# A change to a kernel

A Trainium2 kernel in Tile for eight cores. Each change is traced through the code before it is run; then its result is given, and at the end why.

## The inputs

From the reference program:

~~~python
D_MODEL = 2048
BATCH = 1
SEQ = 256
DEPTH = 1
D_MIX = D_MODEL
A_HEADS = 4
A_HEAD_DIM = 128
A_VDIM = 2 * A_HEAD_DIM
A_WIDTH = A_HEADS * A_VDIM
Q_BLOCK = 128
M_HEADS = 4
M_QK_DIM = 128
M_VDIM = 256
M_WIDTH = M_HEADS * M_VDIM
M_CHUNK = 128
CONV_K = 4
GATE_CAP = 15.0
D_FF = 256 * ((8 * D_MODEL // 3 + 255) // 256)
EPS = 1e-6
SPLIT_SIZES = [
    A_HEADS * 2 * A_HEAD_DIM,
    A_HEADS * 2 * A_HEAD_DIM,
    A_WIDTH,
    M_HEADS * M_QK_DIM,
    M_HEADS * M_QK_DIM,
    M_WIDTH,
    M_WIDTH,
    M_HEADS,
    M_HEADS,
]
N_IN = sum(SPLIT_SIZES)
kernel_name = 'hymba_style_diffattn_mlstm_macaron'
_drawn_inputs = setup_float32
def setup_float32(seed: int = 0) -> dict:
    key = jax.random.key(0)
    ks = jax.random.split(key, 24)
    f32 = jnp.float32
    def nrm(k, shape, scale):
        return jax.random.normal(k, shape, f32) * scale
    def gain(k, shape):
        return 1.0 + 0.02 * jax.random.normal(k, shape, f32)
    f_bias = jnp.linspace(3.0, 6.0, M_HEADS, dtype=f32)[None, :] + nrm(ks[13], (DEPTH, M_HEADS), 0.1)
    return {
        'x': nrm(ks[0], (BATCH, SEQ, D_MODEL), 1.0),
        'ffn1_norm': gain(ks[1], (DEPTH, D_MODEL)),
        'ffn1_w_gate': nrm(ks[2], (DEPTH, D_MODEL, D_FF), D_MODEL ** -0.5),
        'ffn1_w_up': nrm(ks[3], (DEPTH, D_MODEL, D_FF), D_MODEL ** -0.5),
        'ffn1_w_down': nrm(ks[4], (DEPTH, D_FF, D_MODEL), D_FF ** -0.5),
        'mix_norm': gain(ks[5], (DEPTH, D_MODEL)),
        'w_in': nrm(ks[6], (DEPTH, D_MODEL, N_IN), D_MODEL ** -0.5),
        'lam_q1': nrm(ks[7], (DEPTH, A_HEAD_DIM), 0.1),
        'lam_k1': nrm(ks[8], (DEPTH, A_HEAD_DIM), 0.1),
        'lam_q2': nrm(ks[9], (DEPTH, A_HEAD_DIM), 0.1),
        'lam_k2': nrm(ks[10], (DEPTH, A_HEAD_DIM), 0.1),
        'attn_head_norm': gain(ks[11], (DEPTH, A_HEADS, A_VDIM)),
        'conv_w': nrm(ks[12], (DEPTH, CONV_K, 1, 2 * M_HEADS * M_QK_DIM), CONV_K ** -0.5),
        'conv_b': nrm(ks[14], (DEPTH, 2 * M_HEADS * M_QK_DIM), 0.01),
        'b_igate': nrm(ks[15], (DEPTH, M_HEADS), 0.1),
        'b_fgate': f_bias,
        'mlstm_head_norm': gain(ks[16], (DEPTH, M_HEADS, M_VDIM)),
        'w_out': nrm(ks[17], (DEPTH, D_MIX, D_MODEL), D_MIX ** -0.5),
        'ffn2_norm': gain(ks[18], (DEPTH, D_MODEL)),
        'ffn2_w_gate': nrm(ks[19], (DEPTH, D_MODEL, D_FF), D_MODEL ** -0.5),
        'ffn2_w_up': nrm(ks[20], (DEPTH, D_MODEL, D_FF), D_MODEL ** -0.5),
        'ffn2_w_down': nrm(ks[21], (DEPTH, D_FF, D_MODEL), D_FF ** -0.5),
        'final_norm': gain(ks[22], (D_MODEL,)),
    }
def setup_float32(seed=0):
    import zlib
    import numpy as np
    out = dict(_drawn_inputs(seed))
    spreads = {}
    factors = {'ffn1_norm': 5.133,
     'mix_norm': 2.869,
     'lam_k1': 3.802,
     'lam_q2': 3.709,
     'attn_head_norm': 142.518,
     'conv_b': 64.0,
     'b_igate': 200.0,
     'mlstm_head_norm': 188.994,
     'ffn2_norm': 28.343,
     'final_norm': 22.564}
    for name, (base, spread) in spreads.items():
        noise = np.random.default_rng([zlib.crc32(name.encode()), seed]).standard_normal(out[name].shape)
        drawn = base * np.exp(spread * noise) if base else spread * noise
        out[name] = __import__('jax').numpy.asarray(drawn.astype(out[name].dtype))
    for name, factor in factors.items():
        out[name] = (out[name] * factor).astype(out[name].dtype)
    return out
def setup_inputs():
    return {k: jnp.asarray(v).astype(jnp.bfloat16) for k, v in setup_float32(0).items()}
~~~

## The kernel

This version passes the check below. Parts that the changes do not touch are left out, as marked.

~~~python
import numpy as np
import concourse.bass as bass
from concourse import mybir
BF = mybir.dt.bfloat16
F32 = mybir.dt.float32
F16 = mybir.dt.float16
AF = mybir.ActivationFunctionType
OP = mybir.AluOpType
AX = mybir.AxisListType
ALL8 = ("core_a", "core_b", "hbm")
HEAD = ("core_b", "hbm")
def input_shard_spec():
    return {
        "ffn1_w_gate": (None, None, ALL8),
        "ffn1_w_up": (None, None, ALL8),
        "ffn1_w_down": (None, ALL8, None),
        "mix_norm": (None, ALL8),
        "ffn2_norm": (None, ALL8),
        "final_norm": (ALL8,),
        "w_out": (None, None, ALL8),
        "ffn2_w_gate": (None, None, ALL8),
        "ffn2_w_up": (None, None, ALL8),
# ... lines 23 to 26 left out
def kernel(tc, ins, outs):
    nc = tc.nc
    PE, V, S, P = nc.tensor, nc.vector, nc.scalar, nc.gpsimd
    out = outs[0]
    EPS = 1e-6
    D = 2048
    NEG = -1.0e30
    SC = 128.0 ** -0.5
    LAM_INIT = 0.2
    HSC = 1.0 / 16
    XSC = 1.0 / 16
    SYNC_DEP = mybir.DependencyInfo(mybir.DependencyClass.Sync, mybir.DependencyReason.DATA)
    table = np.zeros((8, 128, 12), np.float32)
# ... lines 40 to 50 left out
    ):
        def acc(shape, dt=F32):
            return accp.tile(shape, dt, name="acc", tag="acc")
        def mx(shape, dt=F32):
            return mxp.tile(shape, dt, name="mx", tag="mx")
        ET = mybir.EngineType
# ... lines 57 to 59 left out
        def wload(dst, src, depth=3):
            d = nc.sync.dma_start(out=dst, in_=src)
            if len(stream) >= depth:
                tc.add_manual_dep(d.ins, stream[-depth].ins.name, SYNC_DEP, reason="pace")
            stream.append(d)
            return d
        def table(n):
            S.add_instruction(mybir.InstLoadActFuncSet(name=nc.get_next_instruction_name(), act_func_set_id=n, ins=[], outs=[]))
        LNEXP, SILU = 6, 18
        stgA = one.tile([16, 128], BF, name="stgA")
        nc.scalar.dma_start(out=stgA[:], in_=ins["ffn1_norm"][0].rearrange("(k i) -> k i", i=128))
        table(LNEXP)
        xin = [one.tile([128, D], BF, name="xin%d" % a, tag="xa%d" % a) for a in range(2)]
        xsrc = ins["x"][0].rearrange("(a p) c -> p a c", p=128)
        def xload(cq):
            for a in range(2):
                nc.sync.dma_start(
                    out=xin[a][:, cq * 512:(cq + 1) * 512],
                    in_=xsrc[:, a, cq * 512:(cq + 1) * 512])
# ... lines 79 to 83 left out
        def gu_tiles():
            return (one.tile([128, 16, 2, 256], BF, name="WA", tag="WA"),
                    one.tile([128, 16, 2, 448], BF, name="WB", tag="WB"))
        def load_a(WA, ga, ua, k0, k1, n, depth=8):
            for k in range(k0, k1, n):
                for i, src in enumerate((ga, ua)):
                    yield wload(WA[:, k:k + n, i, :], src[:, k:k + n, 0:256], depth)
        def load_b(WB, ga, ua, n=4, depth=3):
            for k in range(0, 16, n):
                for i, src in enumerate((ga, ua)):
                    yield wload(WB[:, k:k + n, i, :], src[:, k:k + n, 256:704], depth)
# ... lines 95 to 106 left out
        wd1 = one.tile([128, 6, D], BF, name="wd1", tag="wd")
# ... lines 108 to 112 left out
        xown = one.tile([128, 2, 256], BF, name="xown")
        nc.sync.dma_start(out=xown[:], in_=xsrc[:, :, bass.ds(pid * 256, 256)])
        flags = one.tile([128, 12], F32, name="flags")
        nc.sync.dma_start(out=flags[:], in_=flag_dram[bass.ds(pid, 1), :, :].rearrange("o p c -> p (o c)"))
        wi = ins["w_in"][0].rearrange("(k p) c -> p k c", p=128)
        WT = one.tile([128, 16, 512], BF, name="WT")
        WV = one.tile([128, 16, 264], BF, name="WV")
# ... lines 120 to 126 left out
        wm = one.tile([128, 128], BF, name="wm")
        V.memset(wm[:], 1.0)
        identb = one.tile([128, 128], BF, name="identb")
        identf = one.tile([128, 128], F32, name="identf")
        tri = one.tile([128, 128], F32, name="tri")
        maskT = one.tile([128, 128], F32, name="maskT")
        maskN = one.tile([128, 128], BF, name="maskN")
        def sel(t, init, op, fill, cm, st):
            P.memset(t[:], init)
            P.affine_select(out=t[:], in_=t[:], compare_op=op, fill=fill, base=0,
                            pattern=[[st, 128]], channel_multiplier=cm)
# ... lines 138 to 142 left out
        onesf = one.tile([128, 128], F32, name="onesf")
        V.memset(onesf[:], 1.0)
        onesb = one.tile([128, 1], BF, name="onesb")
        V.memset(onesb[:], 1.0)
        negbig = one.tile([128, 128], F32, name="negbig")
        V.memset(negbig[:], NEG)
        epst = one.tile([128, 1], F32, name="epst")
        V.memset(epst[:], EPS)
        m15 = one.tile([128, 1], F32, name="m15")
        V.memset(m15[:], -15.0)
        epsx = one.tile([128, 1], F32, name="epsx")
        V.memset(epsx[:], EPS * XSC * XSC)
        stgB = one.tile([18, 128], BF, name="stgB")
# ... lines 156 to 164 left out
        lamr = one.tile([1, 4, 128], BF, name="lamr")
        for i, n in enumerate(("lam_q1", "lam_q2", "lam_k1", "lam_k2")):
            P.dma_start(out=lamr[:, i, :], in_=ins[n][:, :])
        gbr = one.tile([1, 8], BF, name="gbr")
        P.dma_start(out=gbr[:, 0:4], in_=ins["b_igate"][:, :])
        P.dma_start(out=gbr[:, 4:8], in_=ins["b_fgate"][:, :])
        gfr = one.tile([1, 256], BF, name="gfr")
        P.dma_start(out=gfr[:], in_=ins["final_norm"].rearrange("(o c) -> o c", o=1))
        PB = [one.tile([128, 8, 256], F16, name="PB%d" % a, tag="xa%d" % a) for a in range(2)]
        RB = [one.tile([128, 8, 256], F16, name="RB%d" % a) for a in range(2)]
        XS = [[one.tile([128, 256], BF if s else F16, name="XS%d%d" % (s, a)) for a in range(2)] for s in range(2)]
        XG0 = [one.tile([128, 8, 256], F16, name="XG0%d" % a) for a in range(2)]
        XF = [one.tile([128, 8, 258], BF, name="XF%d" % a) for a in range(2)]
        XG = [[t[:] for t in XG0], [t[:, :, 0:256] for t in XF]]
        SS = [[one.tile([1, 128], F32, name="SS%d%d" % (s, a)) for a in range(2)] for s in range(2)]
        SG = [[one.tile([8, 128], F32, name="SG%d%d" % (s, a)) for a in range(2)] for s in range(2)]
        YS = [one.tile([128, 256], BF, name="YS%d" % a) for a in range(2)]
        YG = [t[:].bitcast(BF) for t in RB]
        HS = [[one.tile([128, 256], BF, name="HS%d%d" % (a, g)) for g in range(2)]
              + [one.tile([128, 128], BF, name="HS%d2" % a), one.tile([64, 128], BF, name="HS%d3" % a)] for a in range(2)]
        HG = [[XG0[a][:].bitcast(BF), RB[a][:].bitcast(BF), one.tile([128, 8, 128], BF, name="HG%d2" % a)[:],
               one.tile([128, 9, 128], BF, name="HG%d3" % a)[:]]
              for a in range(2)]
        FS = [[one.tile([128, 128], BF, name="FSA%d" % a), one.tile([128, 65], F32, name="FSB%d" % a)] for a in range(2)]
        FG = XF
        shared = [t[:] for t in (*RB, *XG0, *XF, *SG[0], *SG[1])] + [HG[a][g] for a in range(2) for g in (2, 3)]
        with tc.collective(replica_groups=[list(range(8))], shared_outs=shared, sems=32) as cc:
            sem_iter = iter(cc.sems)
            def gather(dst, src, pat="R p f -> S p R f", whole=None, kind="repeat"):
                s = next(sem_iter)
                n = cc.remote_dma_broadcast_einops(dst, src, remote_sem=s, **{kind: pat})
                cc.wait_inc(s, n, acquire=[whole if whole is not None else dst])
            def warm(n, w=256, rhs=None):
                for _ in range(n):
                    pw = mx([128, w])
                    mm = PE.matmul(pw[:], lhsT=wm[:], rhs=rhs if rhs is not None else WV[:, 0, 0:256], start=True, stop=True)
                return mm
            warm(30, 128, wm[:])
            pA = mx([128, 16], BF)
            PE.transpose(pA[:, :], stgA[:], identb[0:16, 0:16])
            g1 = one.tile([128, 16], F32, name="g1")
            V.tensor_copy(g1[:], pA[:])
            xT = one.tile([128, 16, 256], F16, name="xT", tag="xT")
            def transposes(kg):
                pt = mx([128, 2, 256], BF)
                for kk in range(2):
                    for a in range(2):
                        k = kg * 2 + kk
                        PE.transpose(pt[:, kk, a * 128:(a + 1) * 128], xin[a][:, k * 128:(k + 1) * 128], identb[:])
                V.tensor_tensor(out=xT[:, kg * 2, :], in0=pt[:, 0, :], in1=g1[:, kg * 2:kg * 2 + 1].to_broadcast([128, 256]), op=OP.mult)
                S.activation(xT[:, kg * 2 + 1, :], pt[:, 1, :], AF.Identity, scale=g1[:, kg * 2 + 1:kg * 2 + 2])
            Rb1 = one.tile([128, 256], F32, name="Rb1")
            ss4 = one.tile([128, 2, 4], F32, name="ss4")
            def square(q):
                for a in range(2):
                    junk = wrk.tile([128, 512], BF, name="junk", tag="E1", bufs=1)
                    S.activation(junk[:], xin[a][:, q * 512:(q + 1) * 512], AF.Square, accum_out=ss4[:, a, q:q + 1])
            def x_stats():
                ssx = one.tile([128, 2], F32, name="ssx")
                V.reduce_sum(ssx[:], ss4[:], axis=AX.X)
                lnx = one.tile([128, 2], F32, name="lnx")
                S.activation(lnx[:], ssx[:], AF.Ln, scale=1.0 / D, bias=epst[:])
                rx = one.tile([128, 2], F32, name="rx")
                S.activation(rx[:], lnx[:], AF.Exp, scale=-0.5)
                table(SILU)
                dgs = []
                for a in range(2):
                    dg = wrk.tile([128, 128], F32, name="dg", tag="dg")
# ... lines 233 to 235 left out
            def x_rows(dgs):
                pr = acc([128, 256])
                for a, dg in enumerate(dgs):
                    PE.matmul(pr[:, a * 128:(a + 1) * 128], lhsT=onesf[:], rhs=dg[:], start=True, stop=True)
                V.tensor_copy(Rb1[:], pr[:])
            def silu_mul(hdst, pg, pu, R, shape, tagx, sc=1.0):
                gp = wrk.tile(shape, F32, name="gp", tag="gp" + tagx)
                V.tensor_tensor(out=gp[:], in0=pg, in1=R, op=OP.mult)
                e = wrk.tile(shape, F32, name="e", tag="e" + tagx)
                S.activation(e[:], gp[:], AF.Silu)
                gu = wrk.tile(shape, F32, name="gu", tag="gp" + tagx)
                V.scalar_tensor_tensor(out=gu[:], in0=pu, scalar=sc, in1=R, op0=OP.mult, op1=OP.mult)
                V.tensor_tensor(out=hdst, in0=gu[:], in1=e[:], op=OP.mult)
            hT = one.tile([128, 6, 256], F16, name="hT")
            V.memset(hT[64:128, 5, :], 0.0)
            def gu_mm(pt, W, c0, k, xk, f0=0, n=256):
                for i in range(2):
                    PE.matmul(pt[:, i, f0:f0 + n], lhsT=W[:, k, i, c0:c0 + 128], rhs=xk,
                              start=(k == 0 and i == 0), stop=(k == 15), skip_group_check=True)
            def ffn1_evac(j, pt):
                silu_mul(hT[:, j, :], pt[:, 0, :], pt[:, 1, :], Rb1[:], [128, 256], "", HSC)
            pts = [acc([128, 2, 256]) for _ in range(2)]
            def first_tiles(k0, k1):
                for k in range(k0, k1):
                    for j in range(2):
                        gu_mm(pts[j], WA1, j * 128, k, xT[:, k, :])
# ... lines 262 to 281 left out
            first_tiles(14, 16)
            p2, p5 = mx([128, 2, 256]), mx([128, 256])
            def half_tile(k0, k1):
                for k in range(k0, k1):
                    for i in range(2):
                        PE.matmul(p5[i * 64:(i + 1) * 64, :], lhsT=WB1[:, k, i, 384:448], rhs=xT[:, k, :],
                                  start=(k == 0), stop=(k == 15), skip_group_check=True)
            def tile_b(j, pt, k0, k1):
                for k in range(k0, k1):
                    gu_mm(pt, WB1, (j - 2) * 128, k, xT[:, k, :])
            mm34 = [None]
            def tiles34(pt, a, ks, js=(3, 4)):
                ta = slice(a * 128, (a + 1) * 128)
                for j in js:
                    for k in ks:
                        for i in range(2):
                            mm34[0] = PE.matmul(pt[:, 2 * (j - 3) + i, :], lhsT=WB1[:, k, i, (j - 2) * 128:(j - 1) * 128], rhs=xT[:, k, ta],
                                      start=(k == 0 and i == 0 and j == 3), stop=(k == 15), skip_group_check=True)
            def evac34(pt, a):
                ta = slice(a * 128, (a + 1) * 128)
                for j in (3, 4):
                    silu_mul(hT[:, j, ta], pt[:, 2 * (j - 3), :], pt[:, 2 * (j - 3) + 1, :], Rb1[:, ta], [128, 128], "h", HSC)
            p34 = mx([128, 4, 128])
            p34b = mx([128, 4, 128])
            def chunk(c):
                tile_b(2, p2, 2 * c, 2 * c + 2)
                tiles34(p34, 0, range(2 * c, 2 * c + 2))
# ... lines 309 to 315 left out
            chunk(3)
            pB = acc([128, 18], BF)
            PE.transpose(pB[:], stgB[:], identb[0:18, 0:18])
            pb = one.tile([128, 18], F32, name="pb")
            V.tensor_copy(pb[:], pB[:])
            rowf = one.tile([1, 10], F32, name="rowf")
            lamp = one.tile([1, 2, 128], F32, name="lamp")
# ... lines 323 to 326 left out
            dgw = one.tile([128, 8, 128], BF, name="dgw")
            for i in range(8):
                P.tensor_scalar(out=dgw[:, i, :], in0=identf[:], scalar1=pb[:, 8 + i:9 + i], scalar2=None, op0=OP.mult)
            onesr = one.tile([1, 128], BF, name="onesr")
# ... lines 331 to 333 left out
            half_tile(4, 12)
            pbc = acc([128, 10])
            PE.matmul(pbc[:], lhsT=onesf[0:1, :], rhs=rowf[:], start=True, stop=True)
            bc = one.tile([128, 10], F32, name="bc")
            V.tensor_copy(bc[:], pbc[:])
            pgf = acc([128, 256])
            PE.matmul(pgf[:], lhsT=onesr[:], rhs=gfr[:], start=True, stop=True)
            gfb = one.tile([128, 256], F32, name="gfb")
            S.copy(gfb[:], pgf[:])
            chunk(6)
            chunk(7)
            ffn1_evac(2, p2)
            evac34(p34, 0)
            pds = [acc([128, 4, 128]) for _ in range(4)]
            def down0(j, first, last):
                for d in range(16):
                    PE.matmul(pds[d // 4][:, d % 4, :], lhsT=wd1[:, j, d * 128:(d + 1) * 128], rhs=hT[:, j, 0:128],
                              start=(first and d % 4 == 0), stop=last, skip_group_check=True)
            def put_part(a, q, pd):
                dst = PB[a][:, q * 2:q * 2 + 2, :].rearrange("p s f -> p (s f)")
                if q % 2 == 0:
                    V.tensor_copy(dst, pd[:].rearrange("p i f -> p (i f)"))
                else:
                    S.copy(dst, pd[:].rearrange("p i f -> p (i f)"))
            down0(0, True, False)
            half_tile(12, 16)
# ... lines 360 to 365 left out
            yA = one.tile([128, 2], F32, name="yA")
            V.tensor_scalar(out=yA[:], in0=pb[:, 4:6], scalar1=flags[:, 0:1], scalar2=1.0 - LAM_INIT, op0=OP.mult, op1=OP.mult)
            yB = one.tile([128, 2], F32, name="yB")
            V.tensor_scalar(out=yB[:], in0=pb[:, 6:8], scalar1=flags[:, 1:2], scalar2=None, op0=OP.mult)
            bgate = one.tile([128, 2], F32, name="bgate")
            bg8 = one.tile([128, 8], F32, name="bg8")
# ... lines 372 to 376 left out
            down0(4, False, True)
            for q, pd in enumerate(pds):
                put_part(0, q, pd)
            gather(RB[0][:], PB[0][:], "R p S f -> S p R f", kind="rearrange")
            wo = one.tile([128, 16, 256], BF, name="wo", tag="xT")
            wos = ins["w_out"][0].rearrange("(k p) c -> p k c", p=128)
            WA2, WB2 = gu_tiles()
            wd2 = one.tile([128, 44, 256], BF, name="wd2", tag="wd")
# ... lines 385 to 402 left out
            def release(n, inst):
                for i in range(n):
                    d = next(loads2, None)
                    if d is not None and i == 0:
                        tc.add_manual_dep(d.ins, inst.ins.name, SYNC_DEP, reason="after exchange")
            next(loads2)
            dmm = [None]
            def down1(q0, pds):
                ta = slice(128, 256)
                for n, js in enumerate(((0, 1, 2, 5), (3, 4))):
                    for q, pd in zip((q0, q0 + 1), pds):
                        for j in js:
# ... lines 415 to 421 left out
                if q0 == 2:
                    gather(RB[1][:], PB[1][:], "R p S f -> S p R f", kind="rearrange")
            def send_x(s, a, i, psrc, scale, gcol):
                ta = slice(a * 128, (a + 1) * 128)
                ci = slice(i * 128, (i + 1) * 128)
                V.scalar_tensor_tensor(out=XR[:, i, ta], in0=psrc, scalar=scale, in1=XR[:, i, ta], op0=OP.mult, op1=OP.add)
                V.tensor_scalar(out=XS[s][a][:, ci], in0=XR[:, i, ta], scalar1=pb[:, gcol + i:gcol + i + 1], scalar2=None, op0=OP.mult)
                gather(XG[s][a][:, :, ci], XS[s][a][:, ci])
            def squares(a):
                sq = wrk.tile([128, 2, 128], BF, name="sq", tag="sq")
                S.activation(sq[:], XR[:, :, a * 128:(a + 1) * 128], AF.Square)
                return sq
            def send_stats(s, a, sq):
                ps = mx([1, 128])
                for i in range(2):
                    PE.matmul(ps[:], lhsT=onesb[:], rhs=sq[:, i, :], start=(i == 0), stop=(i == 1))
                S.copy(SS[s][a][:], ps[:])
                gather(SG[s][a][:], SS[s][a][:], "R o t -> S (R o) t")
            def recv_stats(s, a, nat):
                pr = mx([128, 129])
                PE.matmul(pr[:, 0:128], lhsT=onesf[0:8, :], rhs=SG[s][a][:], start=True, stop=True)
                n = 128
                if nat:
                    PE.matmul(pr[:, 128:129], lhsT=SG[s][a][:], rhs=onesf[0:8, 0:1], start=True, stop=True)
                    n = 129
                ln = wrk.tile([128, 129], F32, name="lnr", tag="lnr")
                q = XSC * XSC if s == 0 else 1.0
                S.activation(ln[:, 0:n], pr[:, 0:n], AF.Ln, scale=q / D, bias=epsx[:] if s == 0 else epst[:])
                Rb = one.tile([128, 129], F32, name="Rb%d%d" % (s, a))
                S.activation(Rb[:, 0:n], ln[:, 0:n], AF.Exp, scale=-0.5)
                return Rb
            def sum1(a):
                for i in range(2):
                    pS = acc([128, 128])
                    for r in range(8):
                        PE.matmul(pS[:], lhsT=identb[:], rhs=RB[a][:, r, i * 128:(i + 1) * 128], start=(r == 0), stop=(r == 7))
                    send_x(0, a, i, pS[:], 0.5 / HSC, 0)
                return squares(a)
            tiles34(p34b, 1, range(6, 13))
            release(3, mm34[-1])
            XR = one.tile([128, 2, 256], F32, name="XR")
            px = mx([128, 2, 256], BF)
            for i in range(2):
                for a in range(2):
                    PE.transpose(px[:, i, a * 128:(a + 1) * 128], xown[:, a, i * 128:(i + 1) * 128], identb[:])
            S.copy(XR[:], px[:])
            tiles34(p34b, 1, range(13, 16))
            evac34(p34b, 1)
            table(LNEXP)
            le = one.tile([128, 2], F32, name="le")
            S.activation(le[:], bc[:, 0:2], AF.Exp)
            nlam = one.tile([128, 1], F32, name="nlam")
            V.tensor_tensor(out=nlam[:], in0=le[:, 1:2], in1=le[:, 0:1], op=OP.subtract)
            V.tensor_scalar(out=nlam[:], in0=nlam[:], scalar1=-LAM_INIT, scalar2=None, op0=OP.add)
            wg8 = wrk.tile([128, 16, 8], F32, name="wg8", tag="E0", bufs=1)
            V.tensor_tensor(out=wg8[:], in0=WV[:, :, 256:264], in1=flags[:, 4:12].unsqueeze(1).to_broadcast([128, 16, 8]), op=OP.mult)
            wg2 = one.tile([128, 16, 2], F32, name="wg2")
            V.reduce_sum(wg2[:], wg8[:].rearrange("p k (i h) -> p k i h", i=2), axis=AX.X)
            V.tensor_copy(WV[:, :, 256:258], wg2[:])
            dn = down1(0, [mx([128, 4, 128]) for _ in range(2)])
            next(dn)
            next(dn)
            sq0 = sum1(0)
            next(dn)
            for _ in dn:
                pass
            dn = down1(2, [acc([128, 4, 128]) for _ in range(2)])
            next(dn)
            next(dn)
            release(3, dmm[0])
            send_stats(0, 0, sq0)
            for _ in dn:
                pass
            T4 = one.tile([128, 4, 259], F16, name="T4")
            V.memset(T4[:, :, 0:3], 0.0)
            Vt = [one.tile([128, 257], F16, name="Vt%d" % a) for a in range(2)]
            for a in range(2):
                V.memset(Vt[a][:, 256:257], 1.0)
            CN = one.tile([128, 257], BF, name="CN")
            m1 = one.tile([128, 1], F32, name="m1")
            Yg = [None, None]
            gates = [None, None]
            def sc1(a, nm, w=1):
                return one.tile([128, w], F32, name="%s_%d" % (nm, a))
            G = [{}, {}]
            KO = list(range(0, 16, 2)) + list(range(1, 16, 2))
            def xk(a, k):
                return XG[0][a][:, k // 2, (k % 2) * 128:(k % 2 + 1) * 128]
            def pv(a, k0, k1):
                if k0 == 0:
                    G[a]["pV"] = acc([128, 258])
                for n in range(k0, k1):
                    k = KO[n]
                    mm = PE.matmul(G[a]["pV"][:], lhsT=xk(a, k), rhs=WV[:, k, 0:258], start=(n == 0), stop=(n == 15))
                return mm
            def rows(a):
                G[a]["Rb"] = recv_stats(0, a, True)
            def gate(a):
                Rb = G[a]["Rb"]
                pV = G[a]["pV"]
                e2 = sc1(a, "e2", 2)
                V.scalar_tensor_tensor(out=e2[:], in0=pV[:, 256:258], scalar=Rb[:, 128:129], in1=bgate[:], op0=OP.mult, op1=OP.add)
                V.tensor_scalar(out=e2[:], in0=e2[:], scalar1=600.0, scalar2=-600.0, op0=OP.min, op1=OP.max)
                S.activation(e2[:], e2[:], AF.Exp, scale=2.0 / 15.0)
                G[a]["e2"] = e2
            def gate_b(a):
                e2, Rb, pV = G[a]["e2"], G[a]["Rb"], G[a]["pV"]
                V.tensor_scalar(out=e2[:], in0=e2[:], scalar1=1.0, scalar2=None, op0=OP.add)
                V.reciprocal(e2[:], e2[:])
                lnv = sc1(a, "lnv")
                S.activation(lnv[:], e2[:, 1:2], AF.Exp, scale=30.0, bias=m15[:])
                S.activation(lnv[:], lnv[:], AF.Ln, bias=1.0)
                th = sc1(a, "th")
                V.tensor_scalar(out=th[:], in0=e2[:, 0:1], scalar1=-30.0, scalar2=15.0, op0=OP.mult, op1=OP.add)
                S.activation(Vt[a][:, 0:256], pV[:, 0:256], AF.Identity, scale=Rb[:, 128:129])
                G[a].update(th=th, lnv=lnv)
            def tproj(a, g, k0=0, k1=16):
                if g % 2 == 0 and k0 == 0:
                    G[a]["pT"] = acc([128, 2, 128])
                for k in range(k0, k1):
                    mm = PE.matmul(G[a]["pT"][:, g % 2, :], lhsT=WT[:, k, g * 128:(g + 1) * 128], rhs=xk(a, k), start=(k == 0), stop=(k == 15))
                return mm
            def tevac(a, h):
                V.scalar_tensor_tensor(out=T4[:, 2 * h:2 * h + 2, 3 + a * 128:3 + (a + 1) * 128], in0=G[a]["pT"][:], scalar=(1.0, SC)[h],
                                       in1=G[a]["Rb"][:, 0:128].unsqueeze(1).to_broadcast([128, 2, 128]), op0=OP.mult, op1=OP.mult)
            def decay(a):
                th, lnv = G[a]["th"], G[a]["lnv"]
                pU = mx([128, 128])
                PE.matmul(pU[:], lhsT=lnv[:].to_broadcast([128, 128]), rhs=tri[:], start=True, stop=False)
                PE.matmul(pU[:], lhsT=th[:].to_broadcast([128, 128]), rhs=identf[:], start=False, stop=True)
                cm = mx([128, 2])
                PE.matmul(cm[:, 0:1], lhsT=tri[:], rhs=lnv[:], start=True, stop=True)
                PE.matmul(cm[:, 1:2], lhsT=onesf[:], rhs=lnv[:], start=True, stop=True)
                Mb = one.tile([128, 128], F32, name="Mb%d" % a)
                V.tensor_tensor_scan(out=Mb[:], data0=pU[:], data1=negbig[:], initial=(0.0 if a == 0 else m1[:]), op0=OP.max, op1=OP.max)
                u = sc1(a, "u")
                V.tensor_tensor(out=u[:], in0=cm[:, 0:1], in1=th[:], op=OP.add)
                ar = wrk.tile([128, 128], F32, name="ar", tag="ar", bufs=1)
                V.tensor_tensor(out=ar[:], in0=maskT[:], in1=Mb[:], op=OP.subtract)
                Dm = wrk.tile([128, 128], F32, name="Dm", tag="Dm", bufs=1)
                S.activation(Dm[:], ar[:], AF.Exp, bias=u[:])
                mj = wrk.tile([128, 128], F32, name="mj", tag="mj", bufs=1)
                mn = sc1(a, "mn")
                V.scalar_tensor_tensor(out=mj[:], in0=Mb[:], scalar=1.0, in1=identf[:], op0=OP.mult, op1=OP.mult, accum_out=mn[:])
                V.tensor_tensor(out=mn[:], in0=cm[:, 0:1], in1=mn[:], op=OP.subtract)
                G[a]["em"] = em = sc1(a, "em")
                S.activation(em[:], mn[:], AF.Exp)
                G[a]["Dm"] = Dm
                if a == 0:
                    V.tensor_tensor(out=m1[:], in0=Mb[:, 127:128], in1=cm[:, 1:2], op=OP.subtract)
                    nM = sc1(a, "nM")
                    V.tensor_scalar(out=nM[:], in0=Mb[:, 127:128], scalar1=-1.0, scalar2=None, op0=OP.mult)
                    G[a]["ws"] = ws = sc1(a, "ws")
                    S.activation(ws[:], u[:], AF.Exp, bias=nM[:])
                else:
                    G[a]["gM"] = gM = wrk.tile([128, 128], F32, name="gM", tag="gM", bufs=1)
                    S.activation(gM[:], Mb[:], AF.Exp, scale=-1.0, bias=m1[:])
            def conv(a):
                pc = mx([128, 2, 128])
                for c in range(2):
                    for j in range(4):
                        PE.matmul(pc[:, c, :], lhsT=dgw[:, c * 4 + j, :], rhs=T4[:, c, a * 128 + j:a * 128 + j + 128], start=(j == 0), stop=(j == 3))
                z = wrk.tile([128, 2, 128], F32, name="z", tag="z", bufs=1)
                for c in range(2):
                    V.tensor_scalar(out=z[:, c, :], in0=pc[:, c, :], scalar1=pb[:, 16 + c:17 + c], scalar2=-80.0, op0=OP.add, op1=OP.max)
                ez = wrk.tile([128, 2, 128], F32, name="ez", tag="ez", bufs=1)
                S.activation(ez[:], z[:], AF.Exp, scale=-1.0)
                S.activation(ez[:], ez[:], AF.Ln, bias=1.0)
                S.activation(ez[:], ez[:], AF.Exp, scale=-1.0)
                G[a]["z"], G[a]["ez"] = z, ez
            def qk_mul(a):
                G[a]["qk"] = qk = one.tile([128, 2, 128], BF, name="qk%d" % a)
                V.tensor_tensor(out=qk[:], in0=G[a]["z"][:], in1=G[a]["ez"][:], op=OP.mult)
            def mscore(a):
                qk = G[a]["qk"]
                pK = mx([128, 128])
                PE.matmul(pK[:], lhsT=qk[:, 1, :], rhs=qk[:, 0, :], start=True, stop=True)
                G[a]["sw"] = sw = wrk.tile([128, 128], BF, name="sw", tag="sw", bufs=1)
                V.scalar_tensor_tensor(out=sw[:], in0=pK[:], scalar=SC, in1=G[a]["Dm"][:], op0=OP.mult, op1=OP.mult)
                if a == 0:
                    pk = mx([128, 128], BF)
                    PE.transpose(pk[:], qk[:, 1, :], identb[:])
                    G[a]["kn"] = kn = wrk.tile([128, 128], BF, name="kn", tag="kn", bufs=1)
                    S.activation(kn[:], pk[:], AF.Identity, scale=G[a]["ws"][:])
                else:
                    G[a]["qg"] = qg = wrk.tile([128, 128], BF, name="qg", tag="qg", bufs=1)
                    V.scalar_tensor_tensor(out=qg[:], in0=qk[:, 0, :], scalar=SC, in1=G[a]["gM"][:], op0=OP.mult, op1=OP.mult)
            def state():
                pC = mx([128, 257])
                PE.matmul(pC[:], lhsT=G[0]["kn"][:], rhs=Vt[0][:], start=True, stop=True)
                S.copy(CN[:], pC[:])
            def mread(a):
                G[a]["pN"] = pN = acc([128, 257])
                if a == 1:
                    PE.matmul(pN[:], lhsT=G[a]["qg"][:], rhs=CN[:], start=True, stop=False)
                PE.matmul(pN[:], lhsT=G[a]["sw"][:], rhs=Vt[a][:], start=(a == 0), stop=True)
            def mdiv(a):
                pN = G[a]["pN"]
                G[a]["den"] = den = sc1(a, "den")
                V.scalar_tensor_tensor(out=den[:], in0=pN[:, 256:257], scalar=-1.0, in1=G[a]["em"][:], op0=OP.mult, op1=OP.max)
                V.tensor_tensor(out=den[:], in0=pN[:, 256:257], in1=den[:], op=OP.max)
                V.reciprocal(den[:], den[:])
                G[a]["yn"] = yn = wrk.tile([128, 256], F32, name="yn", tag="yn", bufs=1)
                V.tensor_scalar(out=yn[:], in0=pN[:, 0:256], scalar1=den[:], scalar2=flags[:, 1:2], op0=OP.mult, op1=OP.mult)
            def scores(a):
                ta = slice(3 + a * 128, 3 + (a + 1) * 128)
                K = 128 * (a + 1)
                pS = mx([128, 2, K])
                for c in range(2):
                    for kb in range(a + 1):
                        diag = kb == a
                        o = pS[:, c, kb * 128:(kb + 1) * 128]
                        PE.matmul(o, lhsT=T4[:, c, ta], rhs=T4[:, 2 + c, 3 + kb * 128:3 + (kb + 1) * 128], start=True, stop=not diag)
                        if diag:
                            mm = PE.matmul(o, lhsT=identb[:], rhs=maskN[:], start=False, stop=True)
                nm = sc1(a, "nm", 2)
                V.reduce_max(nm[:], pS[:], axis=AX.X, negate=True)
                E = wrk.tile([128, 2, K], F16, name="E", tag="E%d" % a, bufs=1)
                sm = sc1(a, "sm", 2)
                for c in range(2):
                    S.activation(E[:, c, :], pS[:, c, :], AF.Exp, bias=nm[:, c:c + 1], accum_out=sm[:, c:c + 1])
                G[a]["E"], G[a]["sm"] = E, sm
                return mm
            def gate_clamp(a):
                ta = slice(3 + a * 128, 3 + (a + 1) * 128)
                G[a]["eo"] = eo = wrk.tile([128, 2, 128], F32, name="eo", tag="eo", bufs=1)
                V.tensor_scalar(out=eo[:], in0=T4[:, 2:4, ta], scalar1=-80.0 * SC, scalar2=None, op0=OP.max)
            def out_gate(a):
                eo = G[a]["eo"]
                S.activation(eo[:], eo[:], AF.Exp, scale=-1.0 / SC)
                S.activation(eo[:], eo[:], AF.Ln, bias=1.0)
                S.activation(eo[:], eo[:], AF.Exp, scale=-1.0)
            def out_gain(a):
                eo = G[a]["eo"]
                for i in range(2):
                    V.tensor_scalar(out=eo[:, i, :], in0=eo[:, i, :], scalar1=yB[:, i:i + 1], scalar2=yA[:, i:i + 1], op0=OP.mult, op1=OP.add)
            def weights(a):
                E, sm = G[a]["E"], G[a]["sm"]
                rs = sc1(a, "rs", 2)
                V.reciprocal(rs[:], sm[:])
                dw = wrk.tile([128, 2, 128], F16, name="dw", tag="dw", bufs=1)
                V.tensor_scalar(out=dw[:, 0, :], in0=identb[:], scalar1=rs[:, 0:1], scalar2=None, op0=OP.mult)
                V.tensor_scalar(out=dw[:, 1, :], in0=identb[:], scalar1=rs[:, 1:2], scalar2=nlam[:], op0=OP.mult, op1=OP.mult)
                G[a]["dw"] = dw
            def weights_mm(a):
                E, dw = G[a]["E"], G[a]["dw"]
                pw = mx([128, a + 1, 128])
                for kb in range(a + 1):
                    for c in range(2):
                        mm = PE.matmul(pw[:, kb, :], lhsT=E[:, c, kb * 128:(kb + 1) * 128], rhs=dw[:, c, :], start=(c == 0), stop=(c == 1))
                G[a]["wT"] = wT = wrk.tile([128, a + 1, 128], F16, name="wT", tag="wT%d" % a, bufs=1)
                if a == 0:
                    V.tensor_copy(wT[:], pw[:])
                else:
                    S.copy(wT[:], pw[:])
                return mm
            def attend(a):
                wT = G[a]["wT"]
                pO = mx([128, 256])
                for kb in range(a + 1):
                    PE.matmul(pO[:], lhsT=wT[:, kb, :], rhs=Vt[kb][:, 0:256], start=(kb == 0), stop=(kb == a))
                G[a]["yb"] = yb = wrk.tile([128, 256], BF, name="yb", tag="yb")
                V.scalar_tensor_tensor(out=yb[:], in0=pO[:], scalar=flags[:, 0:1], in1=G[a]["yn"][:], op0=OP.mult, op1=OP.add)
            def yrms(a):
                yb = G[a]["yb"]
                ss = sc1(a, "ss")
                jk = wrk.tile([128, 256], BF, name="jk", tag="jk")
                S.activation(jk[:], yb[:], AF.Square, accum_out=ss[:])
                S.activation(ss[:], ss[:], AF.Ln, scale=1.0 / 256, bias=epst[:])
                S.activation(ss[:], ss[:], AF.Exp, scale=-0.5)
                G[a]["dr"] = dr = wrk.tile([128, 128], BF, name="dr", tag="dr")
                V.tensor_scalar(out=dr[:], in0=identb[:], scalar1=ss[:], scalar2=None, op0=OP.mult)
            def send_y(a):
                py = mx([128, 2, 128])
                for i in range(2):
                    mm = PE.matmul(py[:, i, :], lhsT=G[a]["yb"][:, i * 128:(i + 1) * 128], rhs=G[a]["dr"][:], start=True, stop=True)
                for i in range(2):
                    ci = slice(i * 128, (i + 1) * 128)
                    V.tensor_tensor(out=YS[a][:, ci], in0=py[:, i, :], in1=G[a]["eo"][:, i, :], op=OP.mult)
                    gather(YG[a][:, :, ci], YS[a][:, ci])
                return mm
            def w_out(a, i):
                po = acc([128, 128])
                for n, k in enumerate(KO):
                    mm = PE.matmul(po[:], lhsT=wo[:, k, i * 128:(i + 1) * 128],
                                   rhs=YG[a][:, k // 2, (k % 2) * 128:(k % 2 + 1) * 128], start=(n == 0), stop=(n == 15))
                send_x(1, a, i, po[:], 1.0, 2)
                return mm
            def gu_mm2(a, g, parts):
                W = (WA2, WB2)[g]
                G[a]["pt"] = pt = acc([128, 2, 2, 128])
                first = True
                for n, ks in enumerate(parts):
                    for j in range(2):
                        for i in range(2):
                            for k in ks:
                                mm = PE.matmul(pt[:, i, j, :], lhsT=W[:, k, i, j * 128:(j + 1) * 128], rhs=xk2(a, k),
                                               start=first, stop=(n == len(parts) - 1 and k == ks[-1]), skip_group_check=True)
                                first = False
                        yield mm
            PARITY = (KO[0:8], KO[8:16])
            QUADS = [list(range(4 * q, 4 * q + 4)) for q in range(4)]
            WHOLE = (list(range(16)),)
            def xk2(a, k):
                return XG[1][a][:, k // 2, (k % 2) * 128:(k % 2 + 1) * 128]
            def gu_rows(a):
                table(LNEXP)
                Rb = recv_stats(1, a, False)
                table(SILU)
                G[a]["R"] = Rb
                G[a]["R2"] = Rb[:, 0:128].unsqueeze(1).to_broadcast([128, 2, 128])
            def gu_half(a):
                ph = acc([128, 128])
                for k in range(16):
                    for i in range(2):
                        mm = PE.matmul(ph[i * 64:(i + 1) * 64, :], lhsT=WB2[:, k, i, 384:448], rhs=xk2(a, k),
                                  start=(k == 0), stop=(k == 15), skip_group_check=True)
                silu_mul(HS[a][3][:], ph[0:64, :], ph[64:128, :], G[a]["R"][0:64, 0:128], [64, 128], "h")
                gather(HG[a][3][0:64, 1:9, :], HS[a][3][:], whole=HG[a][3])
                gather(HG[a][3][64:128, 0:8, :], HS[a][3][:], whole=HG[a][3])
                return mm
            def gu_out(a, g):
                pt = G[a]["pt"]
                silu_mul(HS[a][g][:].rearrange("p (j t) -> p j t", j=2), pt[:, 0], pt[:, 1], G[a]["R2"], [128, 2, 128], "")
                gather(HG[a][g], HS[a][g][:])
            def gu_last(a):
                pt = acc([128, 2, 128])
                for i in range(2):
                    for k in range(16):
                        mm = PE.matmul(pt[:, i, :], lhsT=WB2[:, k, i, 256:384], rhs=xk2(a, k), start=(k == 0), stop=(k == 15))
                silu_mul(HS[a][2][:], pt[:, 0, :], pt[:, 1, :], G[a]["R"][:, 0:128], [128, 128], "h")
                gather(HG[a][2], HS[a][2][:])
                return mm
            def ffn2_down(a):
                pxn = mx([128, 2, 128])
                for i in range(2):
                    PE.transpose(pxn[:, i, :], XR[:, i, a * 128:(a + 1) * 128], identf[:])
                xn = one.tile([128, 256], F32, name="xn%d" % a)
                S.copy(xn[:], pxn[:].rearrange("p i t -> p (i t)"))
                ssq = sc1(a, "ssq", 2)
                for h in range(2):
                    cs = slice(h * 128, (h + 1) * 128)
                    pd = acc([128, 128])
                    for i in range(4):
                        PE.matmul(pd[:], lhsT=HG[a][3][:, 2 * i + 1, :], rhs=wd2[:, 40 + i, cs], start=(i == 0), stop=False)
# ... lines 767 to 770 left out
                    x3 = wrk.tile([128, 128], F32, name="x3", tag="x3")
                    V.scalar_tensor_tensor(out=x3[:], in0=pd[:], scalar=0.5, in1=xn[:, cs], op0=OP.mult, op1=OP.add)
                    jf = wrk.tile([128, 128], BF, name="jf", tag="jk")
                    S.activation(jf[:], x3[:], AF.Square, accum_out=ssq[:, h:h + 1])
                    dst = FS[a][0][:] if h == 0 else FS[a][1][:].bitcast(BF)[:, 0:128]
                    V.tensor_tensor(out=dst, in0=x3[:], in1=gfb[:, cs], op=OP.mult)
                    if h == 0:
                        gather(FG[a][:, :, 0:128], FS[a][0][:], whole=FG[a][:])
                    else:
                        V.tensor_tensor(out=FS[a][1][:, 64:65], in0=ssq[:, 0:1], in1=ssq[:, 1:2], op=OP.add)
                        gather(FG[a][:].bitcast(F32)[:, :, 64:129], FS[a][1][:], whole=FG[a][:])
            def final(a):
                st = sc1(a, "fst")
                V.reduce_sum(st[:], FG[a][:].bitcast(F32)[:, :, 128:129], axis=AX.XY)
                S.activation(st[:], st[:], AF.Ln, scale=1.0 / D, bias=epst[:])
                S.activation(st[:], st[:], AF.Exp, scale=-0.5)
                ot = one.tile([128, 8, 256], BF, name="ot%d" % a, tag="xa%d" % a)
                for i, q in enumerate((nc.sync, nc.scalar)):
                    rs = slice(4 * i, 4 * i + 4)
                    V.tensor_scalar(out=ot[:, rs, :], in0=FG[a][:, rs, 0:256], scalar1=st[:], scalar2=None, op0=OP.mult)
                    q.dma_start(out=out[0, a * 128:(a + 1) * 128, i * 1024:(i + 1) * 1024], in_=ot[:, rs, :].rearrange("p r c -> p (r c)"))
            release(5, pv(0, 0, 16))
            rows(0)
            gate(0)
            gate_b(0)
            tproj(0, 0)
            sq1 = sum1(1)
            tproj(0, 1)
            tevac(0, 0)
            release(10, tproj(0, 2))
            decay(0)
            conv(0)
            tproj(0, 3)
            send_stats(0, 1, sq1)
            tevac(0, 1)
            gate_clamp(0)
            qk_mul(0)
            out_gate(0)
            pv(1, 0, 4)
            scores(0)
            mscore(0)
            pv(1, 4, 8)
            mread(0)
            weights(0)
            pv(1, 8, 12)
            weights_mm(0)
            state()
            mdiv(0)
            pv(1, 12, 16)
            attend(0)
            out_gain(0)
            yrms(0)
            rows(1)
            gate(1)
            tproj(1, 0)
            release(4, send_y(0))
            gate_b(1)
            tproj(1, 1)
            tevac(1, 0)
            decay(1)
            tproj(1, 2)
            conv(1)
            w_out(0, 0)
            release(10, w_out(0, 1))
            sq0 = squares(0)
            tproj(1, 3)
            tevac(1, 1)
            gate_clamp(1)
            qk_mul(1)
            out_gate(1)
            scores(1)
            send_stats(1, 0, sq0)
            mscore(1)
            weights(1)
            g00 = gu_mm2(0, 0, PARITY)
            next(g00)
            mread(1)
            next(g00)
            weights_mm(1)
            mdiv(1)
            out_gain(1)
            next(g00)
            attend(1)
            yrms(1)
            for _ in g00:
                pass
            gu_rows(0)
            gu_out(0, 0)
            g01 = gu_mm2(0, 1, QUADS)
            next(g01)
            next(g01)
            release(2, send_y(1))
            for _ in g01:
                pass
            gu_out(0, 1)
            w_out(1, 0)
            release(1, w_out(1, 1))
            sq1 = squares(1)
            gu_half(0)
            send_stats(1, 1, sq1)
            release(2, gu_last(0))
            g10 = list(gu_mm2(1, 0, PARITY))
            release(2, g10[-1])
            gu_rows(1)
            gu_out(1, 0)
            gu_half(1)
            list(gu_mm2(1, 1, WHOLE))
            gu_out(1, 1)
            gu_last(1)
            table(LNEXP)
            ffn2_down(0)
            ffn2_down(1)
            final(0)
            final(1)
        region.__exit__(None, None, None)
~~~

## The check

Each version is built for the chip and then run in the instruction-level simulator with its race detector on. The run must end, and the outputs must be finite and agree with the reference within bounds. A version can fail by a data race, a semaphore race, a deadlock, NaN or inf, wrong values, a read of memory that it has not written, or a refusal by the build. The simulator fills memory that was never written with NaN and refuses most reads of bytes that still belong to an earlier tile. Tile gives a tile its slot at its first write; tiles of one tag take their slots in the order in which the code first writes them, while other ready work may be reordered; a deadlock over slots is found when the kernel is built.

## Change 1, to the kernel above

~~~diff
--- before.py
+++ after.py
@@ -598,14 +598,14 @@
                 PE.matmul(pK[:], lhsT=qk[:, 1, :], rhs=qk[:, 0, :], start=True, stop=True)
                 G[a]["sw"] = sw = wrk.tile([128, 128], BF, name="sw", tag="sw", bufs=1)
                 V.scalar_tensor_tensor(out=sw[:], in0=pK[:], scalar=SC, in1=G[a]["Dm"][:], op0=OP.mult, op1=OP.mult)
-                if a == 0:
-                    pk = mx([128, 128], BF)
-                    PE.transpose(pk[:], qk[:, 1, :], identb[:])
-                    G[a]["kn"] = kn = wrk.tile([128, 128], BF, name="kn", tag="kn", bufs=1)
-                    S.activation(kn[:], pk[:], AF.Identity, scale=G[a]["ws"][:])
-                else:
+                if a == 1:
                     G[a]["qg"] = qg = wrk.tile([128, 128], BF, name="qg", tag="qg", bufs=1)
                     V.scalar_tensor_tensor(out=qg[:], in0=qk[:, 0, :], scalar=SC, in1=G[a]["gM"][:], op0=OP.mult, op1=OP.mult)
+            def keys():
+                pk = mx([128, 128], BF)
+                PE.transpose(pk[:], G[0]["qk"][:, 1, :], identb[:])
+                G[0]["kn"] = kn = wrk.tile([128, 128], BF, name="kn", tag="kn", bufs=1)
+                S.activation(kn[:], pk[:], AF.Identity, scale=G[0]["ws"][:])
             def state():
                 pC = mx([128, 257])
                 PE.matmul(pC[:], lhsT=G[0]["kn"][:], rhs=Vt[0][:], start=True, stop=True)
@@ -670,10 +670,7 @@
                     for c in range(2):
                         mm = PE.matmul(pw[:, kb, :], lhsT=E[:, c, kb * 128:(kb + 1) * 128], rhs=dw[:, c, :], start=(c == 0), stop=(c == 1))
                 G[a]["wT"] = wT = wrk.tile([128, a + 1, 128], F16, name="wT", tag="wT%d" % a, bufs=1)
-                if a == 0:
-                    V.tensor_copy(wT[:], pw[:])
-                else:
-                    S.copy(wT[:], pw[:])
+                S.copy(wT[:], pw[:])
                 return mm
             def attend(a):
                 wT = G[a]["wT"]
@@ -700,12 +697,16 @@
                     V.tensor_tensor(out=YS[a][:, ci], in0=py[:, i, :], in1=G[a]["eo"][:, i, :], op=OP.mult)
                     gather(YG[a][:, :, ci], YS[a][:, ci])
                 return mm
-            def w_out(a, i):
-                po = acc([128, 128])
-                for n, k in enumerate(KO):
+            def w_out(a, i, n0=0, n1=16):
+                if n0 == 0:
+                    G[a]["po"] = acc([128, 128])
+                po = G[a]["po"]
+                for n in range(n0, n1):
+                    k = KO[n]
                     mm = PE.matmul(po[:], lhsT=wo[:, k, i * 128:(i + 1) * 128],
                                    rhs=YG[a][:, k // 2, (k % 2) * 128:(k % 2 + 1) * 128], start=(n == 0), stop=(n == 15))
-                send_x(1, a, i, po[:], 1.0, 2)
+                if n1 == 16:
+                    send_x(1, a, i, po[:], 1.0, 2)
                 return mm
             def gu_mm2(a, g, parts):
                 W = (WA2, WB2)[g]
@@ -725,7 +726,8 @@
             def xk2(a, k):
                 return XG[1][a][:, k // 2, (k % 2) * 128:(k % 2 + 1) * 128]
             def gu_rows(a):
-                table(LNEXP)
+                if a == 1:
+                    table(LNEXP)
                 Rb = recv_stats(1, a, False)
                 table(SILU)
                 G[a]["R"] = Rb
@@ -797,70 +799,71 @@
             sq1 = sum1(1)
             tproj(0, 1)
             tevac(0, 0)
-            release(10, tproj(0, 2))
+            send_stats(0, 1, sq1)
+            tproj(0, 2, 0, 8)
+            conv(0)
+            release(9, tproj(0, 2, 8, 16))
             decay(0)
-            conv(0)
             tproj(0, 3)
-            send_stats(0, 1, sq1)
             tevac(0, 1)
             gate_clamp(0)
-            qk_mul(0)
-            out_gate(0)
             pv(1, 0, 4)
             scores(0)
+            qk_mul(0)
+            pv(1, 4, 8)
             mscore(0)
-            pv(1, 4, 8)
+            weights(0)
+            rows(1)
+            pv(1, 8, 12)
             mread(0)
-            weights(0)
-            pv(1, 8, 12)
             weights_mm(0)
-            state()
             mdiv(0)
+            out_gate(0)
             pv(1, 12, 16)
+            gate(1)
             attend(0)
+            yrms(0)
             out_gain(0)
-            yrms(0)
-            rows(1)
-            gate(1)
+            gate_b(1)
             tproj(1, 0)
-            release(4, send_y(0))
-            gate_b(1)
+            keys()
             tproj(1, 1)
             tevac(1, 0)
+            release(4, send_y(0))
+            state()
             decay(1)
-            tproj(1, 2)
+            tproj(1, 2, 0, 8)
             conv(1)
-            w_out(0, 0)
-            release(10, w_out(0, 1))
-            sq0 = squares(0)
+            tproj(1, 2, 8, 16)
             tproj(1, 3)
             tevac(1, 1)
             gate_clamp(1)
+            w_out(0, 0, 0, 8)
+            scores(1)
             qk_mul(1)
+            w_out(0, 0, 8, 16)
+            mscore(1)
+            w_out(0, 1, 0, 8)
+            weights(1)
+            release(10, w_out(0, 1, 8, 16))
+            sq0 = squares(0)
+            mread(1)
+            weights_mm(1)
+            mdiv(1)
             out_gate(1)
-            scores(1)
             send_stats(1, 0, sq0)
-            mscore(1)
-            weights(1)
+            attend(1)
+            yrms(1)
+            out_gain(1)
             g00 = gu_mm2(0, 0, PARITY)
             next(g00)
-            mread(1)
             next(g00)
-            weights_mm(1)
-            mdiv(1)
-            out_gain(1)
-            next(g00)
-            attend(1)
-            yrms(1)
+            release(2, send_y(1))
             for _ in g00:
                 pass
             gu_rows(0)
             gu_out(0, 0)
-            g01 = gu_mm2(0, 1, QUADS)
-            next(g01)
-            next(g01)
-            release(2, send_y(1))
-            for _ in g01:
+            for _ in gu_mm2(0, 1, QUADS):
                 pass
             gu_out(0, 1)
             w_out(1, 0)
@@ -870,7 +873,7 @@
             send_stats(1, 1, sq1)
             release(2, gu_last(0))
             g10 = list(gu_mm2(1, 0, PARITY))
-            release(2, g10[-1])
+            release(99, g10[-1])
             gu_rows(1)
             gu_out(1, 0)
             gu_half(1)
~~~

### Trace

1. Hunks in order.
 - `mscore` loses its `a == 0` branch; new `keys()` holds it (one mx bank, wrk tag "kn").
 - `weights_mm` always evacuates with `S.copy` (mx `pw`, tags "wT0"/"wT1").
 - `w_out` gains `n0, n1`; its acc bank is kept in `G[a]["po"]`.
 - `gu_rows` loads LNEXP only for `a == 1`.
 - The main sequence is reordered: `send_stats(0,1)`, `conv`, `qk_mul`, `rows(1)`, `gate(1)`, `gate_b(1)`, `out_gate`, `send_y`, split `tproj`, split `w_out`, `g00`. One `release(10)` becomes 9.
 - The last `release(2, g10[-1])` becomes `release(99, ...)`.

2. Names for `keys()`. It reads `G[0]["qk"]`, set by `qk_mul(0)`, and `G[0]["ws"]`, set in `decay(0)`; both calls precede it. `qk0` is its own tile in `one`, so `qk_mul(1)` writes `qk1` instead. `state()` follows `keys()` and reads "kn"; `CN` is then written before `mread(1)`. Operands are unchanged: a BF transpose into a BF PSUM tile, ScalarE out to SBUF.

3. `S.copy(wT[:], pw[:])` for a=0: shape [128,1,128], F32 PSUM to F16 SBUF. ScalarE may read PSUM, and the narrow write goes to SBUF, not PSUM. Legal.

4. Does the split `w_out` accumulate properly? For `(0,0,0,8)`, n=0 starts and n=1..7 add; `(0,0,8,16)` takes the same `po`, n=15 stops and `send_x` runs. Only then does `w_out(0,1,0,8)` replace `po`. Between the halves PE writes `pS` of `scores(1)`, an mx tile. The Trainium skill's PSUM page says a start clears bits over its own bank only, and two live tiles do not share a bank. The first half reads KO[0:8], even k, columns 0:128 of YG[0]; `send_y(0)` has gathered both halves earlier.

5. Split `tproj(0,2)`: k0=0 allocates `pT`, k0=8 does not. `conv(0)` in between uses mx. `tevac(0,0)` has read the old `pT` before the replacement. For a=1, `tevac(1,0)` likewise precedes `tproj(1,2,0,8)`. `tproj(·,3)` starts in the same bank only after group 2 has k=15 done, so cleared bits hurt nothing.

6. Is `conv(0)` before `decay(0)` fed? It reads T4[:,0:2] columns 0..130: the memset gives 0..2, `tevac(0,0)` gives 3..130. `conv(1)` reads 128..258, the last part from `tevac(1,0)`, called before it. Both fed.

7. Single-buffer tags.
 - z/ez: `conv(0)`, `qk_mul(0)` reads, then `conv(1)`.
 - Dm: `decay(0)`, `mscore(0)`, then `decay(1)`.
 - sw: `mscore(0)`, `mread(0)`, then `mscore(1)`.
 - dw: `weights(0)`, `weights_mm(0)`, then `weights(1)`.
 - yn: `mdiv(0)`, `attend(0)`, then `mdiv(1)`.
 - eo: `gate_clamp(0)`, `out_gate(0)`, `out_gain(0)`, then `send_y(0)` reads it; `gate_clamp(1)` comes after `send_y(0)`.
 No new tile needs a slot whose last reader is issued later. A slot cycle on these tags is ruled out.

8. PSUM slots. The pool sizes are in left-out lines, but four acc tiles `pds` and three mx tiles (p2, p5, p34) are live together earlier. With four each, acc order from `pv(0)`: pV0, pT, pS, pS, pT(2/3), pV1, pN0, pT1, pT1(2/3), po, po, pN1, pt.
 - Before pV1, pN0 and pT1 are written, `pT` is freed by `tevac(0,0)` and the sums by `send_x`, all called earlier.
 - Before the first `po`, pV1 has had its last reader, `gate_b(1)`. pN0 has had its last reader, `mdiv(0)`, before that too.
 - Before pN1 and g00's pt, pT1 is freed by `tevac(1,0)` and pT1(2/3) by `tevac(1,1)`, both called earlier.
 The mx tiles are evacuated inside their own functions, whose other inputs (Dm, ws, dr, eo) are all produced earlier. No allocation waits on later code.

9. Data order for a=1: `rows(1)` follows `send_stats(0,1,sq1)`, so SG[0][1] is gathered before it is read. `gate(1)` follows `pv(1,12,16)`, so pV1 is whole. `gate_b(1)` gives th, lnv and Vt[1] before `decay(1)`, `mread(1)` and `attend(1)`. `mdiv(1)` gives yn before `attend(1)`; `yrms(1)` gives dr before `send_y(1)`. `em` comes from `decay`. `squares(0)` follows both `send_x(1,0,·)`.

10. Can a peer overwrite a gather target still being read here?
 - YG[0] lies on RB[0]: a peer's `send_y(0)` needs this core's XS[0][0], made from `pS` after its RB[0] reads.
 - YG[1] on RB[1]: same through XS[0][1].
 - HG[0][0] on XG0[0]: a peer's `gu_out(0,0)` needs the data of this core's `send_y(0)`, which depends on pv(0) and, through T4 and `eo`, on `tproj(0,3)`.
 - HG[1][0] on XG0[1]: likewise through `send_y(1)`.
 - HG[a][1] on RB[a]: needs this core's statistics, taken from XR after `w_out(a,·)` read YG[a].
 - FG on XF: needs every HG part from this core, each made after its XF reads.
 These chains are data dependences, so the move does not loosen them.

11. Semaphores: `next(sem_iter)` is called in one program order on all cores, and the number of gathers is unchanged. Each increment keeps its own semaphore. For deadlock, each receive follows its own send in program order, and `rows(1)` on PE waits for statistics whose sends depend only on earlier work.

12. Activation tables: without the LNEXP load in `gu_rows(0)`, which set is active? `table(LNEXP)` stands before `le`, and the next printed SILU load is in `gu_rows(0)`, after its Ln and Exp. `out_gate(1)` and `yrms(1)` stand before that. Between it and `gu_rows(1)` only Silu, Square and copies run, and `a == 1` still loads LNEXP. The removed load was redundant in code order.

13. `g00` yields 4 times (2 parts, 2 j): two `next`, then `send_y(1)`, then the rest; `first` starts the bank once. `G[0]["pt"]` is read by `gu_out(0,0)` before `gu_mm2(0,1)` replaces it.

14. Weight loads. Counting the initial `next`: formerly 12 before `tproj(0,2)`, then 22, 26, 36, 38, 39, 41, 43. Now 12, 21, 25, 35, 37, 38, 40, and then all. Is any load now written after its reader? `w_out(0,0)` sees 25 instead of 26; g00 sees 35 instead of 36. `gu_mm2(0,1)` formerly saw 36 for quads 0 and 1 and 38 for the rest; now 37 for all. `gu_half(0)` sees 38 instead of 39. The order of `loads2` is partly left out, so the deciding load cannot be placed. `wd2`, read only in `ffn2_down`, plausibly fills the tail, and release(99) empties the rest before it. The old total was at most 43, so nothing is lost at the end.

15. Does release make a cycle? Load 36 waits on the matmul of `send_y(1)`; ahead of it PE runs half of g00, which needs WA2. If WA2 is within 35 loads, no cycle arises; the printed lines do not show otherwise.

16. Weighing: every printed dependence closes. The riskiest new access is g00 and `gu_mm2(0,1)` reading weights with one load fewer issued, resting on the left-out load order; a miss there would show as unwritten or stale memory. The next riskiest, `eo` reuse, is closed by `send_y(0)` preceding `gate_clamp(1)`. The forecast is a pass.

Verdict before the run: it passes the check (chance of passing: 77 in 100).

### Result

The version passed the check.

## Why change 1 passed

A near version read memory that it had not written, or went out of bounds:

~~~text
concourse.bass_interp.WorkerFailure: Worker process crashed during simulation: 1 (exit code 1), 2 (exit code 1), 3 (exit code 1), 4 (exit code 1), 5 (exit code 1), 6 (exit code 1), 7 (exit code 1), 8 (exit code 1)
Worker 1 raised RuntimeError: Attempt to read data for sbuf tensor wd2_914 (id: 120) accessed memory that's potentially conflicting with
- wd1_158 (line 107, id: 11)
(The other workers' errors are in this exception's `raised`, and on stderr.)
~~~

From that version to this one:

~~~diff
--- before.py
+++ after.py
@@ -874,5 +874,5 @@
             release(2, gu_last(0))
             g10 = list(gu_mm2(1, 0, PARITY))
-            release(2, g10[-1])
+            release(99, g10[-1])
             gu_rows(1)
             gu_out(1, 0)
~~~

It holds at the supply of weight loads. `release` calls `next(loads2, None)`, so a load exists only if some call asks for it. This change turns `release(10, tproj(0, 2))` into `release(9, tproj(0, 2, 8, 16))`.

With a last call of 2, the requests would be 1 + 3 + 3 + 5 + 9 + 4 + 10 + 2 + 1 + 2 + 2 = 42, where the kernel before asked for 43. `release(99, g10[-1])` keeps it right: it calls `next` 99 times, well past the 43 requests that sufficed before, and only its first load gets the manual dependency. It stands before `ffn2_down`, so every `wd2` load is written ahead of its readers.

The near version differs only there, with `release(2, g10[-1])`. Its message says a read of `wd2_914` touched bytes that conflict with `wd1_158`; both tiles carry tag "wd". The kernel before passed with 43 requests, so the load that was never created is the 43rd, and a slice of `wd2` still held `wd1` when `ffn2_down` read it. The generator's order is left out and the message names no slice.

The deciding rule comes from the code (a load not asked for does not exist) and from the message (the simulator refuses most reads of bytes that still belong to an earlier tile, this one included).

On a chip. No chip run of this version is shown, and a pass in the simulator leaves that open.

The trace in hindsight. The forecast was right, but step 14 only half reached the cause: it saw that `release(99)` empties the rest, without counting that a last `release(2)` would stop at 42. Step 14 is false in "36 for quads 0 and 1": `gu_mm2` yields once per j, so two `next(g01)` cover quad 0 only, and quads 1 to 3 came after 38. Its "g00 sees 35 instead of 36" holds only for the first half: the new order puts `release(2, send_y(1))` after two `next(g00)`, so the second half sees 37. Step 16's "one load fewer" is therefore false for that half and for quad 0 of `gu_mm2(0,1)`, which now see one load more.

Steps 14 and 15 rested on the left-out load order, and "plausibly fills the tail" was a guess. The pass settles the doubts on loads 36 to 39 and on a release cycle, for the checker. Step 16 ranked the early readers as riskiest; the near version failed on `wd2`, the tail.

To carry over. When a change alters a count in calls that draw loads from a generator, add up all draws against the former total, and check that a call before the last reader drains the rest.
